# One hybrid decoder layer: delta-rule scan, differential attention, window pooling, gated feed-forward

A Trainium2 kernel in Tile, and a series of changes to it. Each change is traced through the code, then its result is given.

The kernel runs one layer over 512 prompt tokens and 64 sample tokens, with features on the 128 partitions and the 576 tokens along the free dimension. Each fp32 weight and activation of the large products is split into a rounded part and a remainder, and three matmuls per 128-row tile and token part build the product in two-bank `psg` tiles, while the smaller products use the four one-bank slots of `psm`. Python generators write the side work, such as decays, scan, attention heads and output rows: `spawn`, `advance` and `skip` resume them by a modelled clock between the matmuls of the main stream. `ordered` keeps the matmuls and transposes in the order in which the code issues them, and the flags in `done` hold a generator back until its inputs have been issued. Semaphores between engines are derived from each tile's accesses, and a tile takes a slot of its tag at its first write and gives it up after its last access.

## The inputs

The reference program's inputs, by name, type and shape:

~~~text
x_prompt: float32 [1, 512, 1024]
x_sample: float32 [1, 64, 1024]
state_delta: float32 [1, 1, 4, 128, 128]
cache_qkv_conv: float32 [1, 1, 3, 1536]
cache_k: float32 [1, 1, 512, 4, 128]
cache_v: float32 [1, 1, 512, 4, 128]
cache_pool: float32 [1, 1, 15, 512]
cache_ffn_conv: float32 [1, 1, 2, 5632]
norm_mix: float32 [1, 1024]
w_in: float32 [1, 1024, 4104]
a_conv_w: float32 [1, 4, 1536]
a_conv_b: float32 [1, 1536]
a_log: float32 [1, 4]
a_dt_bias: float32 [1, 4]
a_norm: float32 [1, 128]
b_lambda: float32 [1, 4, 64]
b_norm: float32 [1, 128]
c_w: float32 [1, 4, 128, 128]
c_scale: float32 [1, 512]
w_out: float32 [1, 1536, 1024]
norm_ffn: float32 [1, 1024]
ffn_up: float32 [1, 1024, 5632]
ffn_conv_w: float32 [1, 3, 5632]
ffn_conv_b: float32 [1, 5632]
ffn_down: float32 [1, 2816, 1024]
norm_final: float32 [1024]
~~~

## The kernel

This version passes the check below. Parts that the changes do not touch are left out, as marked.

~~~python
from contextlib import ExitStack, contextmanager
import numpy as np
import concourse.bass as bass
import concourse.tile as tile
from concourse import mybir
from concourse._compat import with_exitstack
F32 = mybir.dt.float32
F32R = mybir.dt.float32r
AF = mybir.ActivationFunctionType
ALU = mybir.AluOpType
AX = mybir.AxisListType
P = 128
D = 1024
KT = D // P
NP = 512
NS = 64
T = NP + NS
GAP = 3
SO = NP + GAP
TP = SO + P
CUT = 256
WARM = 16
PARTS = (slice(0, CUT), slice(CUT, T))
O0 = 512 - CUT
O1 = O0 + T
EPS = 1e-6
HEADS = 4
DFF = 2816
FT = DFF // P
NEG = -1e30
LAM_INIT = 0.8 - 0.6
WINDOWS = (2, 4, 8, 16)
PARAMS = (
# ... lines 34 to 50 left out
def hybrid_step(ctx: ExitStack, tc: tile.TileContext, I, O):
    nc = tc.nc
    PSUM = bass.MemoryType.PSUM
    const = ctx.enter_context(tc.tile_pool(name="const", bufs=1))
    wp = ctx.enter_context(tc.tile_pool(name="weights", bufs=2))
    act = ctx.enter_context(tc.tile_pool(name="act", bufs=1))
    dram = ctx.enter_context(tc.tile_pool(name="scratch", bufs=1, space=bass.MemoryType.DRAM))
    psg = ctx.enter_context(tc.tile_pool(name="psg", bufs=2, space=PSUM))
    psm = ctx.enter_context(tc.tile_pool(name="psm", bufs=4, space=PSUM))
    clock = [0.0]
    active = []
    done = set()
    def ordered(ins, ns):
        tc.keep_in_program_order(ins)
        clock[0] += ns
    def mm(out, lhsT, rhs, start=True, stop=True):
        n = 1
        for d in rhs.shape[1:]:
            n *= d
        ordered(nc.tensor.matmul(out, lhsT=lhsT, rhs=rhs, start=start, stop=stop),
                n / 2.4 if rhs.dtype == F32R else max(54, n / 0.6))
    def transpose(out, in_, identity):
        ordered(nc.tensor.transpose(out=out, in_=in_, identity=identity), 107)
    def spawn(gen, delay=0):
        active.append([clock[0] + delay, gen])
    def advance():
        while True:
            due = [c for c in active if c[0] <= clock[0]]
            if not due:
                return
            c = min(due, key=lambda c: c[0])
            try:
                wait = next(c[1])
                c[0] = clock[0] + wait
            except StopIteration:
                active.remove(c)
    def skip():
        clock[0] = max(clock[0], min(c[0] for c in active))
        advance()
    def drive(stream):
        for blocked in stream:
            if blocked:
                skip()
            else:
                advance()
    def after(flag):
        while flag not in done:
            yield True
    def until(test):
        while not test():
            yield 300
    def bank(name="m"):
        return psm.tile([P, 512], F32, name="m")
    NSLOT = 8
    def act_tile():
        return act.tile([P, T], F32R, name="a", bufs=NSLOT)
    w_in, w_out = I["w_in"], I["w_out"]
# ... lines 108 to 131 left out
    def fetch_weight():
        raw = wp.tile([P, 8, P], F32, name="w_raw")
        src = next(sources)
        kt = src.shape[1]
        nc.sync.dma_start(raw[:, :kt], src)
        return raw[:, :kt]
    def split_weight(raw):
        kt = raw.shape[1]
        hi = wp.tile([P, 8, P], F32R, name="w_hi")
        lo = wp.tile([P, 8, P], F32R, name="w_lo")
        nc.scalar.copy(hi[:, :kt], raw)
        last_split[0] = nc.vector.tensor_sub(lo[:, :kt], raw, hi[:, :kt].bitcast(F32)).ins
        return [(hi[:, k], lo[:, k]) for k in range(kt)]
    def load_weight():
        if left[0]:
            left[0] -= 1
            loaded.append(split_weight(pending.pop() if pending else fetch_weight()))
            if left[0] > 4:
                pending.append(fetch_weight())
    def weights():
        if not loaded:
            load_weight()
        ws = loaded.pop(0)
        load_weight()
        return ws
    def gemm(xs):
        ps = psg.tile([P, 1024], F32, name="g")
# ... lines 159 to 169 left out
        return ps
    def accumulate(ps, ws, xs, start, stop):
        for k, ((wh, wl), (xh, xl)) in enumerate(zip(ws, xs)):
            for i, (w, x) in enumerate(((wh, xh), (wh, xl), (wl, xh))):
                for r in PARTS:
                    mm(ps[:, O0:O1][:, r], w, x[:, r], start=start and k + i == 0,
                       stop=stop and k == len(ws) - 1 and i == 2)
                yield False
    def gemm_part(ps, ws, xs, k, r):
        (wh, wl), (xh, xl) = ws[k], xs[k]
        for i, (w, x) in enumerate(((wh, xh), (wh, xl), (wl, xh))):
            mm(ps[:, O0:O1][:, r], w, x[:, r], start=k + i == 0, stop=k == KT - 1 and i == 2)
    def over_tokens(out, r5, pool, stacked=None):
        dg = []
        for c in range(5):
            n = P if c < 4 else NS
            dg.append(pool.tile([P, P], F32, name="dg", bufs=5))
            nc.vector.tensor_scalar_mul(dg[c][:n, :n], ident[:n, :n], r5[:n, c:c + 1])
        yield 2000
        pa, pb = bank(), bank()
        for c in range(5):
            n = P if c < 4 else NS
            mm(pa[:, c * P:(c + 1) * P] if c < 4 else pb[:, :n], ones[:n], dg[c][:n, :n])
        if stacked is not None:
            for m in range(2):
                mm(pb[64 * m:64 * m + 64, 64:65], ident[:NS, :NS], r5[:NS, 4:5])
        nc.scalar.copy(out[:, :NP], pa)
        nc.scalar.copy(out[:, NP:], pb[:, :NS])
        if stacked is not None:
            nc.vector.tensor_copy(stacked, pb[:, 64:65])
    cst = const.tile([P, 4 * P + 64 + 8 + 64], F32, name="cst")
    ones = const.tile([P, P], F32, name="ones")
    par = const.tile([P, 512], F32, name="par")
    epst = const.tile([P, 20], F32, name="mhalf")
# ... lines 204 to 211 left out
    for nm, n in PARAMS:
        off[nm] = o
        o += n
    def col(nm, i):
        return par[:, off[nm] + i:off[nm] + i + 1]
    def rsqrt(out, x, bias=0.0):
        if bias:
            nc.gpsimd.tensor_scalar_add(out, x, bias)
            x = out
        nc.gpsimd.tensor_tensor(out, x, epst[:x.shape[0], :x.shape[1]], op=ALU.pow)
    x1_d = dram.tile([P, KT, T], F32, name="x1_d")
    x2_d = dram.tile([P, KT, T], F32, name="x2_d")
    def wide_pair():
        return [act.tile([P, KT, T], F32R, name="wide", bufs=2) for _ in range(2)]
# ... lines 226 to 228 left out
    ab = abstack.enter_context(tc.tile_pool(name="ab", bufs=1, side="right", reuse_waits="tile"))
    wab = ab.tile([P, KT, P], F32R, name="wab")
    nc.gpsimd.memset(wab.bitcast(F32), 0.0)
    vec = ab.tile([P, 264], F32, name="vec")
    wab_raw = ab.tile([P, KT, 8], F32, name="wab_raw")
    startstack = ExitStack()
    sp = startstack.enter_context(tc.tile_pool(name="start", bufs=1, side="right", reuse_waits="tile"))
    xs = [sp.tile([P, 2, T], F32, name=f"x{j}") for j in range(KT // 2)]
    raws = []
    def load_first(queue, parts):
        for w in range(2):
            if len(raws) <= w:
                raws.append((wp.tile([P, 8, P], F32, name="w_raw"), next(sources)))
            raw, src = raws[w]
            queue.dma_start(raw[:, parts], src[:, parts])
# ... lines 244 to 255 left out
    pg = psg.tile([P, 1024], F32, name="g")
    def keep_warm(n):
        for _ in range(n):
            mm(pg[:, 512:640], ones, ones)
    keep_warm(WARM)
    rstd1 = const.tile([P, T], F32, name="rstd1")
    r5 = const.tile([P, 5], F32, name="r5")
    nc.vector.memset(r5, 1.0)
    qscale = const.tile([P, 5], F32, name="qscale")
    qneg = const.tile([P, 5], F32, name="qneg")
    last_lo = [None]
    def token_sums(sq, r5):
        pss = bank()
        for c in range(5):
            n = P if c < 4 else NS
            mm(pss[:n, c:c + 1], sq[:, c * P:c * P + n], ones[:, 0:1])
        nc.vector.tensor_scalar(r5[:, :4], pss[:, :4], 1.0 / D, EPS, op0=ALU.mult, op1=ALU.add)
        nc.vector.tensor_scalar(r5[:NS, 4:5], pss[:NS, 4:5], 1.0 / D, EPS, op0=ALU.mult, op1=ALU.add)
        rsqrt(r5, r5)
    def first_products():
        his = [wp.tile([P, 8, P], F32R, name="w_hi") for _ in range(2)]
        los = [wp.tile([P, 8, P], F32R, name="w_lo") for _ in range(2)]
        def split_first(r):
            for w in range(2):
                tc.keep_in_program_order(nc.scalar.copy(his[w][:, r], raws[w][0][:, r]))
                nc.vector.tensor_sub(los[w][:, r], raws[w][0][:, r], his[w][:, r].bitcast(F32))
        ps = [psg.tile([P, 1024], F32, name="g") for _ in range(2)]
        total = sp.tile([P, T], F32, name="total")
        def add_squares(j):
            sq = sp.tile([P, 2, T], F32, name="sq", bufs=2)
            tc.keep_in_program_order(nc.scalar.activation(sq.rearrange("p k t -> p (k t)"),
                                                          xs[j].rearrange("p k t -> p (k t)"), AF.Square))
            if j == 0:
                nc.vector.tensor_add(total, sq[:, 0], sq[:, 1])
            else:
                for k in range(2):
                    nc.vector.tensor_add(total, total, sq[:, k])
        for j in range(KT // 2):
            for k in (2 * j, 2 * j + 1):
                x = xs[j][:, k % 2]
                hi, lo = hmix[k]
                tc.keep_in_program_order(nc.scalar.activation(hi, x, AF.Identity, scale=col("norm_mix", k)))
                last_lo[0] = nc.vector.scalar_tensor_tensor(lo, x, col("norm_mix", k), hi.bitcast(F32),
                                                            op0=ALU.mult, op1=ALU.subtract).ins
                if k < 2:
                    split_first((slice(0, 2), slice(2, 8))[k])
                for w in range(2):
                    for i, (a, b) in enumerate(((his, hi), (his, lo), (los, hi))):
                        for r in PARTS:
                            mm(ps[w][:, O0:O1][:, r], a[w][:, k], b[:, r], start=k + i == 0,
                               stop=k == KT - 1 and i == 2)
            if j:
                add_squares(j - 1)
        add_squares(KT // 2 - 1)
        for p in ps:
            yield p
        with tc.issue_after(last_lo[0]):
            nc.vector.tensor_scalar_mul(ah, par[:, oq:oq + 60], 0.5)
            ab_ps = decay_products()
        decay_products_of(ab_ps, range(KT))
        load_weight()
        spawn(scales(total, decay_rows(ab_ps)), 600)
    def scales(total, abT):
        token_sums(total, r5)
        yield 300
        chain = decays(abT)
        wait = next(chain)
        spawn(chain, wait)
        scale = over_tokens(rstd1, r5, sp, qscale[:, 4:5])
        next(scale)
# ... lines 326 to 334 left out
    def finish_start():
        yield from until(lambda: "decays" in done)
        startstack.close()
        abstack.close()
        done.add("start")
    oq = off["a_conv_w"]
    ah = const.tile([P, 60], F32, name="ah")
    ahw = ah[:, :48].rearrange("p (j t) -> p j t", j=4)
    fw = par[:, off["ffn_conv_w"]:][:, :132].rearrange("p (j t) -> p j t", j=3)
    fcor = const.tile([P, 2 * FT, 2], F32, name="fcor")
    def conv_history():
        cache = par[:, off["cache_ffn_conv"]:][:, :88].rearrange("p (j t) -> p j t", j=2)
        tmp = const.tile([P, 2 * FT], F32, name="fcor_t")
        nc.vector.tensor_mul(fcor[:, :, 0], cache[:, 0], fw[:, 0])
        nc.vector.tensor_mul(tmp, cache[:, 1], fw[:, 1])
        nc.vector.tensor_add(fcor[:, :, 0], fcor[:, :, 0], tmp)
        nc.vector.tensor_mul(fcor[:, :, 1], cache[:, 1], fw[:, 0])
    an_h = const.tile([P, 1], F32, name="an_h")
    bn_s = const.tile([P, 1], F32, name="bn_s")
    mixed = {}
    early, early_ps = [], []
    gt = const.tile([P, 5, HEADS], F32, name="gt")
    eb1 = const.tile([P, 5, HEADS], F32, name="eb1")
    dec = const.tile([P, 3, 5, HEADS], F32, name="dec")
    lam = const.tile([P, 4], F32, name="lam")
    coef = const.tile([P, 1], F32, name="coef")
    ngam = const.tile([P, 5, HEADS], F32, name="ngam")
    gsum = const.tile([P, 5, HEADS], F32, name="gsum")
    gsum_d = dram.tile([20, P], F32, name="gsum_d")
# ... lines 364 to 368 left out
    def decay_products():
        nc.vector.tensor_copy(wab[:, :, 0:8], wab_raw)
        nc.vector.tensor_sub(wab[:, :, 32:40], wab_raw, wab[:, :, 0:8].bitcast(F32))
        return [bank() for _ in PARTS]
    def decay_products_of(ps, ks):
        for k in ks:
            for i in range(2):
                for q, r in zip(ps, PARTS):
                    mm(q[:, :r.stop - r.start], wab[:, k], hmix[k][i][:, r],
                       start=k + i == 0, stop=k == KT - 1 and i == 1)
    def decay_rows(ps):
        abT = ab.tile([40, TP], F32, name="abT")
        nc.vector.memset(abT[:, T:], 0.0)
        for q, r in zip(ps, PARTS):
            nc.scalar.copy(abT[:, r], q[:40, :r.stop - r.start])
        return abT
    def lambdas():
        lprod = ab.tile([P, 2, 64], F32, name="lprod")
# ... lines 387 to 392 left out
        nc.vector.tensor_copy(coef[64:], nlam[64:])
        nc.vector.tensor_copy(qscale[:, :4], r5[:, :4])
        nc.vector.tensor_scalar_mul(qneg, qscale, -0.125)
        nc.vector.tensor_scalar_mul(qscale, qscale, 0.125)
        nc.vector.tensor_scalar_mul(an_h, col("a_norm", 0), 0.5)
        nc.vector.tensor_scalar_mul(bn_s, col("b_norm", 0), 1.0 - LAM_INIT)
        conv_history()
    def decays(abT):
        pt = bank()
        for c in range(5):
            mm(pt[:, c * 8:(c + 1) * 8], abT[:, c * P:(c + 1) * P], e40[:40])
        abt = ab.tile([P, 5, 8], F32, name="abt")
        nc.vector.tensor_mul(abt, pt[:, :40].rearrange("p (c e) -> p c e", c=5),
                             r5.unsqueeze(2).broadcast_to([P, 5, 8]))
        y = ab.tile([P, 5, HEADS], F32, name="y")
        nc.vector.tensor_add(y, abt[:, :, 0:4],
                             dtb.rearrange("p (o h) -> p o h", o=1).broadcast_to([P, 5, HEADS]))
        nc.scalar.activation(eb1, abt[:, :, 4:8], AF.Exp, scale=-1.0)
        nc.vector.tensor_scalar_add(eb1, eb1, 1.0)
        t1 = ab.tile([P, 5, HEADS], F32, name="t1")
        t2 = ab.tile([P, 5, HEADS], F32, name="t2")
        z = ab.tile([P, 5, HEADS], F32, name="z")
        z2 = ab.tile([P, 5, HEADS], F32, name="z2")
        nc.vector.scalar_tensor_tensor(t1, y, -1.0, y, op0=ALU.mult, op1=ALU.min)
        nc.scalar.activation(t1, t1, AF.Exp)
        nc.vector.tensor_scalar_add(t2, t1, 2.0)
        nc.vector.reciprocal(t2, t2)
        nc.vector.tensor_mul(z, t1, t2)
        nc.vector.tensor_mul(z2, z, z)
        nc.vector.tensor_scalar_mul(t1, z2, 1.0 / 17)
        for d in (15, 13, 11, 9, 7, 5, 3):
            nc.vector.scalar_tensor_tensor(t1, t1, 1.0 / d, z2, op0=ALU.add, op1=ALU.mult)
        nc.vector.tensor_scalar(t1, t1, 1.0, 2.0, op0=ALU.add, op1=ALU.mult)
        nc.vector.tensor_mul(t1, t1, z)
        nc.vector.scalar_tensor_tensor(t1, y, 0.0, t1, op0=ALU.max, op1=ALU.add)
        ea = ab.tile([P, HEADS], F32, name="ea")
        nc.scalar.activation(ea, alog, AF.Exp)
        nc.vector.scalar_tensor_tensor(gt, t1, -1.0,
                                       ea.rearrange("p (o h) -> p o h", o=1).broadcast_to([P, 5, HEADS]),
                                       op0=ALU.mult, op1=ALU.mult)
        last_gt[0] = nc.vector.memset(gt[64:, 4], 0.0).ins
        yield 7500
        pt = bank()
        gflat = gt.rearrange("p c h -> p (c h)")
        mm(pt[:, 0:20], tri, gflat)
        mm(pt[:, 20:40], strict, gflat)
        mm(pt[:, 40:60], ones, gflat)
        mm(pt[:20, 64:192], gflat, tri)
        nc.scalar.activation(dec.rearrange("p a c h -> p (a c h)"), pt[:, :60], AF.Exp)
        nc.vector.tensor_copy(gsum.rearrange("p c h -> p (c h)"), pt[:, :20])
        grow = ab.tile([20, P], F32, name="grow")
        nc.vector.tensor_copy(grow, pt[:20, 64:192])
        nc.sync.dma_start(gsum_d, grow)
        nc.vector.tensor_scalar_mul(ngam, gam, -1.0)
        done.add("decays")
    cout = const.tile([P, 2, 3, 12], F32, name="cout")
    with ExitStack() as ctx2:
        dp = ctx2.enter_context(tc.tile_pool(name="proj", bufs=1, reuse_waits="tile"))
        L = 15 + NP + 15 + NS
        def kq_tile():
            return dp.tile([P, 2, TP], F32, name="kq", bufs=6)
        def v_tile():
            return dp.tile([P, TP], F32, name="vT", bufs=3)
        def wide_tmp():
            return dp.tile([P, L], F32, name="tmp", bufs=3)
        kq, vT = {}, {}
        blk_d = dram.tile([80, 1024], F32, name="blk")
        inv_d = dram.tile([80, 1024], F32, name="inv")
        hist = par[:, off["cache_qkv_conv"]:][:, :36].rearrange("p (j t) -> p j t", j=3)
        def conv_rows(t, dst, ps, scaled=True):
            n = SO + NS
            u = wide_tmp()[:, :GAP + n]
# ... lines 465 to 476 left out
            def finish():
                for to, _, by in parts:
                    nc.vector.tensor_mul(to, to, by)
                return conv_taps(t, dst, u)
            unscaled.append(finish)
        def conv_taps(t, dst, u):
            n = SO + NS
            c = dst[:, :n]
# ... lines 485 to 496 left out
        def front(h):
            kT, qT = kq[h][:, 0], kq[h][:, 1]
            st = dq.tile([P, 2, 5], F32, name="st", bufs=4)
            kt = dq.tile([P, 5, P], F32, name="kt", bufs=4)
            vs = dq.tile([P, 5, P], F32, name="vs", bufs=4)
            p5 = bank()
            def tokens(src, ps, i):
                parts = []
                for c in range(5):
                    x = ps[:, c * P:(c + 1) * P] if c < 4 else p5[:, i * P:(i + 1) * P]
                    transpose(x, src[:, starts[c]:starts[c] + P], ident)
                    parts.append(x)
                return parts
            sums = dq.tile([P, 5, P], F32, name="XT", bufs=4)
# ... lines 511 to 519 left out
            root = dq.tile([P, 5], F32, name="root", bufs=2)
            rsqrt(root, st[:, 0])
            nc.vector.tensor_mul(root, root, st[:, 0])
            w = dq.tile([P, 5], F32, name="w", bufs=2)
            nc.vector.tensor_mul(w, st[:, 0], eb1[:, :, h])
            nc.vector.reciprocal(w, w)
            wt = dq.tile([P, 5], F32, name="wt", bufs=2)
# ... lines 527 to 529 left out
            for dst, ps, sc in ((kt, pk, wt), (vs, pv, root)):
                for c in range(5):
                    nc.scalar.activation(dst[:, c], ps[c], AF.Copy, scale=sc[:, c:c + 1])
            U = dq.tile([P, 5, 2, P], F32, name="U", bufs=4)
            nc.gpsimd.memset(U[:, 4, :, NS:], 0.0)
            for c in range(5):
                yield 600
                n = P if c < 4 else NS
                r = slice(starts[c], starts[c] + n)
                kk = bank()[:, :2 * n].rearrange("p (i t) -> p i t", i=2)
                mm(kk, kT[:, starts[c]:starts[c] + P], kq[h][:, :, r])
                Dm = dq.tile([P, P], F32, name="tq", bufs=2)[:, :n]
                nc.vector.scalar_tensor_tensor(Dm, sums[:, c, :n], gsum[:, c, h:h + 1], mneg[:, :n],
                                               op0=ALU.subtract, op1=ALU.add)
                nc.scalar.activation(Dm, Dm, AF.Exp)
                nc.vector.scalar_tensor_tensor(U[:, c, :, :n], kk, w[:, c:c + 1],
                                               Dm.unsqueeze(1).broadcast_to([P, 2, n]), op0=ALU.mult, op1=ALU.mult)
            blk = blk_d[20 * h:20 * h + 20]
            for i in range(4):
# ... lines 549 to 576 left out
        def gates():
            yield from until(lambda: "inverted" in done)
            for h in range(HEADS):
                yield from until(lambda: h in zs)
                e = wide_tmp()[:, :T]
                nc.scalar.activation(e, zs[h], AF.Tanh, scale=0.5)
                with tc.issue_after(last_inv[0]):
                    nc.vector.scalar_tensor_tensor(zs[h], e, 1.0, zs[h], op0=ALU.add, op1=ALU.mult)
                yield 1380
            done.add("gates")
        def levels(pair, inv):
            def neg(out, x):
                nc.scalar.activation(out, x, AF.Copy, scale=-1.0)
            lo, hi = slice(0, 32), slice(32, 64)
            lo2, hi2 = slice(64, 96), slice(96, 128)
            for j, f in enumerate(pair):
                Xc = f["Xc"] = dq.tile([P, 5, 32], F32, name="Xc", bufs=2)
                XTc = dq.tile([P, 5, 32], F32, name="XTc")
                XT = f["T"] = dq.tile([P, 5, P], F32, name="XT", bufs=4)
                X64 = f["X64"] = dq.tile([P, 4, 64], F32, name="X64", bufs=2)
# ... lines 597 to 606 left out
            for f in pair:
# ... lines 608 to 613 left out
                Y = f["Y"] = dq.tile([P, 5, 32], F32, name="Y", bufs=2)
# ... lines 615 to 617 left out
            for f in pair:
                XT, Y = f["T"], f["Y"]
# ... lines 620 to 636 left out
            for f in pair:
                XT = f["T"]
# ... lines 639 to 642 left out
        def scan(c):
            n = P if c < 4 else NS
            heads = [fs[h] for h in range(HEADS)]
            for f in heads:
                if c == 4:
                    f["o"] = f["K"]
                    f["sso"] = dq.tile([P, 5], F32, name="sso", bufs=4)
                    nc.vector.memset(f["sso"], 0.0)
                    S = dq.tile([P, P], F32, name="S", bufs=8)
# ... lines 652 to 657 left out
            for f in heads:
# ... lines 659 to 661 left out
                else:
                    mm(f["pa"][:n, 0:P], kq[f["h"]][:, 0, starts[c]:starts[c] + n], f["S"])
                    f["R"] = dq.tile([P, P], F32, name="R", bufs=4)
# ... lines 665 to 667 left out
            for f in heads:
                mm(f["pa"][:n, P:2 * P], f["T"][:n, c, :n], f["R"][:n])
                f["e"] = dq.tile([P, P], F32, name="e", bufs=4)
# ... lines 671 to 676 left out
            for f in heads:
                mm(f["pa"][:, 2 * P:3 * P], f["kt"][:n, c], f["e"][:n])
                Sn = dq.tile([P, P], F32, name="S", bufs=8)
# ... lines 680 to 687 left out
            for f in heads:
# ... lines 689 to 691 left out
                else:
                    tq = dq.tile([P, P], F32, name="tq", bufs=2)
                    nc.scalar.activation(tq[:n], f["pa"][:n, 0:P], AF.Copy, scale=gam[:n, c, f["h"]:f["h"] + 1])
                    nc.vector.tensor_add(oraw[:n, c], tq[:n], f["pa"][:n, 3 * P:4 * P])
                tq = dq.tile([P, P], F32, name="tq", bufs=2)
# ... lines 697 to 703 left out
        def delta_out(f):
            h, oraw, sso, st = f["h"], f["o"], f["sso"], f["st"]
            nc.vector.tensor_scalar_mul(st[:, 1], st[:, 1], EPS * P)
            nc.vector.scalar_tensor_tensor(sso, sso, 1.0 / P, st[:, 1], op0=ALU.mult, op1=ALU.add)
            sc = dq.tile([P, 5], F32, name="osc", bufs=2)
            rsqrt(sc, sso)
            for c in range(5):
                n = P if c < 4 else NS
                nc.vector.tensor_scalar_mul(oraw[:n, c], oraw[:n, c], sc[:n, c:c + 1])
            yield 2500
            pp, p5 = bank(), bank()
            for c in range(5):
                n = P if c < 4 else NS
                transpose(pp[:, c * P:(c + 1) * P] if c < 4 else p5[:, :n], oraw[:n, c], ident[:n, :n])
            z = zs[h]
            nc.vector.scalar_tensor_tensor(z[:, :NP], pp, an_h, z[:, :NP], op0=ALU.mult, op1=ALU.mult)
            nc.vector.scalar_tensor_tensor(z[:, NP:], p5[:, :NS], an_h, z[:, NP:], op0=ALU.mult, op1=ALU.mult)
            pair = kq_tile().bitcast(F32R)
            hi, lo = pair[:, 0, :T], pair[:, 1, :T]
# ... lines 723 to 739 left out
        pout = const.tile([P, 2, 15, 4], F32, name="pout")
        pooled = []
        def pool_rows(g):
            ps = yield from gemm(hmix)
            xp = dp.tile([P, L], F32, name="xp", bufs=4)
# ... lines 745 to 752 left out
        def windows():
            yield from until(lambda: "gates" in done)
            for g in range(4):
# ... lines 756 to 766 left out
                fix = dp.tile([P, 16], F32, name="fix", bufs=2)
# ... lines 768 to 797 left out
        def attention():
            ap = astack.enter_context(tc.tile_pool(name="attn", bufs=2, reuse_waits="tile"))
            pools["attn"] = ap
            flight = [0]
            def value_rows(srcT, h):
                pp, p5 = bank(), bank()
                for c in range(5):
                    n = P if c < 4 else NS
                    transpose(pp[:, c * P:(c + 1) * P] if c < 4 else p5[:NS, :P], srcT[:, c * P:c * P + n], ident)
                sb = ap.tile([P, 5, P], F32, name="v_out", bufs=3)
                nc.vector.tensor_mul(sb[:, :4], pp.rearrange("p (c d) -> p c d", c=4),
                                     r5[:, :4].unsqueeze(2).broadcast_to([P, 4, P]))
                nc.vector.tensor_scalar_mul(sb[:NS, 4], p5[:NS, :P], r5[:NS, 4:5])
                nc.sync.dma_start(O["p_v"][h], sb[:, :4])
                nc.sync.dma_start(O["s_v"][h], sb[:NS, 4])
                return sb
            def cached(h):
                ckT = ap.tile([P, NP], F32, name="ckT")
                nc.sync.dma_start(ckT, I["cache_k"][h])
                cv = ap.tile([P, 4, P], F32, name="cv", bufs=3)
                nc.sync.dma_start(cv, I["cache_v"][h])
                return ckT, cv
            def scores_sample(a):
                qT, kT, ckT = a["qT"], a["kT"], a["ckT"]
                pm, pn = bank(), bank()
                for m in range(2):
                    r = slice(64 * m, 64 * m + 64)
                    mm(pm[r], qT[r, NP:T], ckT[r])
                    mm(pn[r, :NS], qT[r, NP:T], kT[r, NP:T])
                mx = ap.tile([P, 4], F32, name="mx")
                nc.vector.reduce_max(mx[:, 0:1], pm, axis=AX.X)
                nc.vector.reduce_max(mx[:, 1:2], pn[:, :NS], axis=AX.X)
                nc.vector.tensor_max(mx[:, 0:1], mx[:, 0:1], mx[:, 1:2])
                nc.vector.tensor_mul(mx[:, 0:1], mx[:, 0:1], qneg[:, 4:5])
                pr = ap.tile([P, T], F32, name="pr")
                nc.scalar.activation(pr[:, :NP], pm, AF.Exp, scale=qscale[:, 4:5], bias=mx[:, 0:1], accum_out=mx[:, 2:3])
                nc.scalar.activation(pr[:, NP:], pn[:, :NS], AF.Exp, scale=qscale[:, 4:5], bias=mx[:, 0:1],
                                     accum_out=mx[:, 3:4])
                nc.vector.tensor_add(mx[:, 2:3], mx[:, 2:3], mx[:, 3:4])
                nc.vector.reciprocal(mx[:, 2:3], mx[:, 2:3])
                nc.vector.tensor_mul(mx[:, 2:3], mx[:, 2:3], coef)
                ew = ap.tile([P, 64], F32, name="ew")
                nc.vector.tensor_scalar_mul(ew, stack2, mx[:, 2:3])
                return pr, ew
            def values_sample(a, pr, ew):
                pw = bank()
                for c in range(5):
                    n = P if c < 4 else NS
                    mm(pw[:n, c * 64:(c + 1) * 64], pr[:, c * P:c * P + n], ew)
                wt = ap.tile([P, 5, 64], F32, name="wts")
                nc.scalar.copy(wt[:, :4], pw[:, :256].rearrange("p (c q) -> p c q", c=4))
                nc.scalar.copy(wt[:NS, 4], pw[:NS, 256:320])
                yield 2400
                po = pw
                for c in range(5):
                    n = P if c < 4 else NS
                    mm(po[:NS, :P], wt[:n, c], a["cv"][:, c] if c < 4 else a["v"][:NS, 4], start=c == 0, stop=c == 4)
                nc.vector.tensor_copy(a["o"][:NS, 4], po[:NS, :P])
                junk = ap.tile([P, P], F32, name="junk")
                nc.scalar.activation(junk[:NS], a["o"][:NS, 4], AF.Square, accum_out=a["ss"][:NS, 4:5])
                a["left"] -= 1
                flight[0] -= 1
            def scores(a, j):
                nk = (j + 1) * P
                st = ap.tile([P, 4], F32, name="stat", bufs=4)
                pr = []
                maps = [bank()[:, :nk], bank()[:, :nk]]
                for m in range(2):
                    r = slice(64 * m, 64 * m + 64)
                    mm(maps[m], a["qT"][r, j * P:(j + 1) * P], a["kT"][r, :nk])
                for m in range(2):
                    nc.vector.memset(maps[m][:64, nk - 64:], NEG)
                    nc.vector.reduce_max(st[:, m:m + 1], maps[m], axis=AX.X)
                nc.vector.tensor_scalar_mul(st[:, :2], st[:, :2], qneg[:, j:j + 1])
                for m in range(2):
                    p_m = ap.tile([P, NP], F32, name=f"p{m}", bufs=3)
                    nc.scalar.activation(p_m[:, :nk], maps[m], AF.Exp, scale=qscale[:, j:j + 1], bias=st[:, m:m + 1],
                                         accum_out=st[:, 2 + m:3 + m])
                    pr.append(p_m)
                nc.vector.tensor_copy(a["l1"][:, j:j + 1], st[:, 2:3])
                nc.vector.reciprocal(st[:, 3:4], st[:, 3:4])
                nc.vector.scalar_tensor_tensor(st[:, 3:4], st[:, 3:4], nlam, st[:, 2:3], op0=ALU.mult, op1=ALU.mult)
                nc.vector.scalar_tensor_tensor(pr[0][:, :nk], pr[1][:, :nk], st[:, 3:4], pr[0][:, :nk],
                                               op0=ALU.mult, op1=ALU.add)
                return pr[0]
            def values(a, j, pr):
                nk = (j + 1) * P
                pw = bank()
                for c in range(j + 1):
                    transpose(pw[:, c * P:(c + 1) * P], pr[:, c * P:(c + 1) * P], ident)
                wt = ap.tile([P, NP], F32, name="wt")
                nc.scalar.copy(wt[:, :nk], pw[:, :nk])
                yield 400 + nk
                po = pw
                for c in range(j + 1):
                    mm(po[:, :P], wt[:, c * P:(c + 1) * P], a["v"][:, c], start=c == 0, stop=c == j)
                nc.vector.tensor_copy(a["o"][:, j], po[:, :P])
                junk = ap.tile([P, P], F32, name="junk")
                nc.scalar.activation(junk, a["o"][:, j], AF.Square, accum_out=a["ss"][:, j:j + 1])
                a["left"] -= 1
                flight[0] -= 1
            def attn_out(a):
                yield from until(lambda: a["left"] == 0 and "pooled" in done)
                h, oatt, l1s, sso = a["h"], a["o"], a["l1"], a["ss"]
                nc.vector.tensor_mul(l1s, l1s, l1s)
                nc.vector.tensor_scalar_mul(l1s, l1s, EPS)
                nc.vector.scalar_tensor_tensor(sso, sso, 1.0 / P, l1s, op0=ALU.mult, op1=ALU.add)
                sc = ap.tile([P, 5], F32, name="osc")
                rsqrt(sc, sso)
                for c in range(5):
                    n = P if c < 4 else NS
                    nc.vector.tensor_scalar_mul(oatt[:n, c], oatt[:n, c], sc[:n, c:c + 1])
                yield 3500
                pp, p5 = bank(), bank()
                for c in range(5):
                    n = P if c < 4 else NS
                    transpose(pp[:, c * P:(c + 1) * P] if c < 4 else p5[:, :n], oatt[:n, c], ident[:n, :n])
                hi, lo = mixed[4 + h]
                for ps, x, y in ((pp, 0, NP), (p5[:, :NS], NP, T)):
                    nc.scalar.activation(hi[:, x:y], ps, AF.Identity, scale=bn_s)
                    nc.vector.scalar_tensor_tensor(lo[:, x:y], ps, bn_s, hi[:, x:y].bitcast(F32),
                                                   op0=ALU.mult, op1=ALU.subtract)
                done.add(f"out{h}")
            nxt = cached(0)
            yield 3000
            for h in range(HEADS):
                yield from until(lambda: h in aq)
                ckT, cv = nxt
                kT, qT, vf = aq[h]
                nc.sync.dma_start(O["k"][h], kT[:, :T])
                if h < HEADS - 1:
# ... lines 929 to 933 left out
                a["o"] = ap.tile([P, 5, P], F32, name="oatt", bufs=4)
                a["l1"] = ap.tile([P, 5], F32, name="l1s", bufs=4)
                a["ss"] = ap.tile([P, 5], F32, name="sso", bufs=4)
                nc.vector.memset(a["ss"], 0.0)
                nc.vector.memset(a["l1"], 1.0)
                flight[0] += 1
                spawn(values_sample(a, *scores_sample(a)), 6600)
                yield 1500
                for j in (3, 2, 1, 0):
                    yield from until(lambda: flight[0] < 3)
                    flight[0] += 1
                    spawn(values(a, j, scores(a, j)), 2800 + (j + 1) * 450)
                    yield 2700 + (j + 1) * 300
                spawn(attn_out(a), 0)
        zs, fs, pools = {}, {}, {}
        def own_weight(src):
            raw = wp.tile([P, 8, P], F32, name="w_raw")[:, :4]
            nc.sync.dma_start(raw, src)
            hi, lo = (act_tile()[:, :512].rearrange("p (k m) -> p k m", m=P) for _ in range(2))
            nc.scalar.copy(hi, raw)
            nc.vector.tensor_sub(lo, raw, hi.bitcast(F32))
            return [(hi[:, k], lo[:, k]) for k in range(4)]
        def projections():
            nonlocal dq
            for h in range(HEADS):
                kq[h], vT[h] = kq_tile(), v_tile()
                first = first_products() if h == 0 else None
                for i, t in enumerate((4 + h, h, 8 + h)):
# ... lines 962 to 969 left out
                    if h == 1 and i == 0:
                        yield from after("start")
                        dq = dstack.enter_context(tc.tile_pool(name="delta", bufs=1, reuse_waits="tile"))
# ... lines 973 to 996 left out
            for m in range(KT):
                if m == 0:
                    ws, ps = weights(), psg.tile([P, 1024], F32, name="g")
                    for g in range(4):
                        hi, lo = mixed[8 + g]
                        pc = psg.tile([P, 1024], F32, name="g")
# ... lines 1003 to 1013 left out
                xr = pools["attn"].tile([P, T], F32, name="xr")
# ... lines 1015 to 1020 left out
            for m in range(2):
                early_ps.append(psg.tile([P, 1024], F32, name="g"))
# ... lines 1023 to 1027 left out
    with tc.tile_pool(name="ffn", bufs=1, reuse_waits="tile") as fp:
        h2, hid = [], []
        rstd = fp.tile([P, T], F32, name="rstd")
        fout = fp.tile([P, 2, 2, 2 * FT], F32, name="fout")
        fstack = ExitStack()
        def wide_slot(i):
            return fp.tile([P, T], F32R, name=f"w{i}")
        def token_scale(squares):
# ... lines 1036 to 1040 left out
            r5 = fp.tile([P, 5], F32, name="r5")
            nc.vector.memset(r5, 1.0)
            token_sums(sq, r5)
            yield from over_tokens(rstd, r5, fp)
            done.add("rstd")
        def token_rows(m, xr, chunks):
            pp, p5 = bank(), bank() if 4 in chunks else None
            where = {c: (pp[:, c * P:(c + 1) * P], P) if c < 4 else (p5[:NS, :P], NS) for c in chunks}
            for c, (src, n) in where.items():
                transpose(src, xr[:, c * P:c * P + n], ident)
            for c, (src, n) in where.items():
                junk = op["fin"].tile([P, P], F32, name="junk", bufs=2)
                nc.scalar.activation(junk[:n], src, AF.Square, scale=D ** -0.5, accum_out=op["part"][:n, c, m:m + 1])
                nc.vector.tensor_mul(op["yt"][c][m // 4][:n, (m % 4) * P:(m % 4 + 1) * P], src,
                                     op["nf"][:n, m * P:(m + 1) * P])
            return
            yield
        def last_rows(xr, chunks):
            yield from token_rows(KT - 1, xr, chunks)
            part = op["part"]
            for c in chunks:
                n = P if c < 4 else NS
                yt = op["yt"][c]
                ssf = op["fin"].tile([P, 2], F32, name="ssf", bufs=2)
                nc.vector.tensor_add(ssf[:n, 0:1], part[:n, c, KT - 1:], op["sums"][:n, c:c + 1])
                rsqrt(ssf[:n, 1:2], ssf[:n, 0:1])
                dst = O["y_prompt"][c * P:(c + 1) * P] if c < 4 else O["y_sample"]
                nc.vector.tensor_scalar_mul(yt[0][:n], yt[0][:n], ssf[:n, 1:2])
                nc.scalar.activation(yt[1][:n], yt[1][:n], AF.Copy, scale=ssf[:n, 1:2])
                for s, queue in enumerate((nc.sync, nc.scalar)):
                    queue.dma_start(dst[:, s * 512:(s + 1) * 512], yt[s][:n])
        def last_weights():
            tags = [("t", 16)] * 6 + [("u", 2)] * 2 + [("c", 3)] * 2 + [("s", 2)] * 2
            ws = []
            for a in range(0, FT, 8):
                kt = min(8, FT - a)
                raw = wp.tile([P, 8, P], F32, name="w_raw")
                nc.sync.dma_start(raw[:, :kt], I["ffn_down"][KT - 1, :, a:a + kt])
                for b in range(0, kt, 4):
                    n = min(4, kt - b)
                    hi, lo = (fp.tile([P, T], F32R, name=nm, bufs=bufs)[:, :n * P].rearrange("p (k m) -> p k m", m=P)
# ... lines 1082 to 1087 left out
        def feed_forward():
            squares = []
            for m in range(KT):
# ... lines 1091 to 1099 left out
                hi = fp.tile([P, T], F32R, name="t", bufs=16)
                lo = fp.tile([P, T], F32R, name="t", bufs=16)
# ... lines 1102 to 1108 left out
            def conv(t, ps):
                u = fp.tile([P, T], F32, name="u", bufs=2)
                nc.vector.tensor_mul(u, ps[:, O0:O1], rstd)
                c = fp.tile([P, T], F32, name="c", bufs=3)
# ... lines 1113 to 1123 left out
            for f in range(FT):
# ... lines 1125 to 1134 left out
                s = fp.tile([P, T], F32, name="s", bufs=2)
# ... lines 1136 to 1148 left out
            fin = op["fin"] = fstack.enter_context(tc.tile_pool(name="fin", bufs=1, reuse_waits="tile"))
            op["nf"] = fin.tile([P, D], F32, name="nf")
            nc.sync.dma_start(op["nf"], I["norm_final"].partition_broadcast(P))
            op["yt"] = [[fp.tile([P, T], F32R, name="t", bufs=16).bitcast(F32)[:, :512] for _ in range(2)]
                        for c in range(5)]
            op["part"] = fin.tile([P, 5, KT], F32, name="part")
            op["sums"] = fin.tile([P, 5], F32, name="sums")
            nc.vector.memset(op["part"], 0.0)
            for m in range(KT - 1):
# ... lines 1158 to 1160 left out
                xr = fin.tile([P, T], F32, name="xr", bufs=2)
# ... lines 1162 to 1166 left out
            xr = fin.tile([P, T], F32, name="xr", bufs=2)
            nc.sync.dma_start(xr, x2_d[:, KT - 1])
            for x, y, chunks in ((2 * P, T, (2, 3, 4)), (0, 2 * P, (0, 1))):
                ps = bank()[:, :y - x]
                for i, ((wh, wl), (xh, xl)) in enumerate(zip(ws, hid)):
                    for j, (w, h) in enumerate(((wh, xh), (wh, xl), (wl, xh))):
                        mm(ps, w, h[:, x:y], start=i + j == 0, stop=i == FT - 1 and j == 2)
                        yield False
                    if chunks[0] == 2 and i == 12:
                        nc.vector.reduce_sum(op["sums"], op["part"], axis=AX.X)
                        nc.vector.tensor_scalar_add(op["sums"], op["sums"], EPS)
                nc.vector.tensor_add(xr[:, x:y], xr[:, x:y], ps)
                spawn(last_rows(xr, chunks), 1000)
        drive(feed_forward())
        while active:
            skip()
        fstack.close()
_OUTS = (
    ("y_prompt", (NP, D)), ("y_sample", (NS, D)), ("p_delta", (HEADS, P, P)), ("s_delta", (HEADS, P, P)),
    ("conv", (P, 2, 3, 12)), ("k", (HEADS, P, T)), ("p_v", (HEADS, P, 4, P)), ("s_v", (HEADS, NS, P)),
    ("pool", (P, 2, 15, 4)), ("ffn", (P, 2, 2, 2 * FT)),
)
OUT_K = (0, 1, 2, 3, 8, 9, 10, 11, 4, 5, 6, 7)
def _feeds(inputs):
    def get(nm, *shape):
        return np.asarray(inputs[nm]).reshape(shape)
    def tiles(w):
        k, m = w.shape
        return w.reshape(k // P, P, m // P, P).transpose(2, 1, 0, 3)
# ... lines 1196 to 1215 left out
def _returned(o):
    def rows(a):
        return a.transpose(1, 2, 3, 0).reshape(a.shape[1], a.shape[2], -1)
    conv, pool, ffn = (rows(o[nm]) for nm in ("conv", "pool", "ffn"))
    k = o["k"].transpose(2, 0, 1)
    v = o["p_v"].transpose(2, 1, 0, 3).reshape(NP, HEADS, P)
    out = (o["y_prompt"][None], o["y_sample"][None], o["p_delta"], o["s_delta"], conv[0], conv[1], k[:NP], k[NP:],
           v, o["s_v"].transpose(1, 0, 2), pool[0], pool[1], ffn[0], ffn[1])
    return tuple(np.ascontiguousarray(a if i < 2 else a[None, None]) for i, a in enumerate(out))
def kernel(**inputs):
# ... lines 1226 to 1231 left out
    for nm, a in feeds.items():
        arrays[f"in_{nm}_dram"] = a
        ins[nm] = nc.dram_tensor(f"in_{nm}_dram", a.shape, mybir.dt.from_np(a.dtype), kind="ExternalInput").ap()
    for nm, shape in _OUTS:
        outs[nm] = nc.dram_tensor(f"out_{nm}_dram", shape, F32, kind="ExternalOutput").ap()
# ... lines 1237 to 1241 left out
~~~

## The check

Each version is built for the chip and then run in the instruction-level simulator with its race detector on. The run must end, and the outputs must be finite and agree with the reference within bounds. A version can fail by a data race (a PSUM bank conflict among them), a semaphore race, a deadlock, NaN or inf, wrong values, a read of memory that it has not written, or a refusal by the build. The simulator fills memory that was never written with NaN and refuses most reads of bytes that still belong to an earlier tile. Tile gives a tile its slot at its first write; tiles of one tag take their slots in the order in which the code first writes them, while other ready work may be reordered; a deadlock over slots is found when the kernel is built.

## Change 1, to the kernel above

~~~diff
--- before.py
+++ after.py
@@ -19,7 +19,7 @@
 SO = NP + GAP
 TP = SO + P
 CUT = 256
-WARM = 16
+WARM = 12
 PARTS = (slice(0, CUT), slice(CUT, T))
 O0 = 512 - CUT
 O1 = O0 + T
@@ -275,10 +275,20 @@
     def first_products():
         his = [wp.tile([P, 8, P], F32R, name="w_hi") for _ in range(2)]
         los = [wp.tile([P, 8, P], F32R, name="w_lo") for _ in range(2)]
-        def split_first(r):
-            for w in range(2):
-                tc.keep_in_program_order(nc.scalar.copy(his[w][:, r], raws[w][0][:, r]))
-                nc.vector.tensor_sub(los[w][:, r], raws[w][0][:, r], his[w][:, r].bitcast(F32))
+        def split_first(w, r):
+            tc.keep_in_program_order(nc.scalar.copy(his[w][:, r], raws[w][0][:, r]))
+            nc.vector.tensor_sub(los[w][:, r], raws[w][0][:, r], his[w][:, r].bitcast(F32))
+        def scaled_rows(k):
+            x = xs[k // 2][:, k % 2]
+            hi, lo = hmix[k]
+            tc.keep_in_program_order(nc.scalar.activation(hi, x, AF.Identity, scale=col("norm_mix", k)))
+            last_lo[0] = nc.vector.scalar_tensor_tensor(lo, x, col("norm_mix", k), hi.bitcast(F32),
+                                                        op0=ALU.mult, op1=ALU.subtract).ins
+        def products(w, k):
+            hi, lo = hmix[k]
+            for i, (a, b) in enumerate(((his, hi), (los, hi), (his, lo))):
+                for r in PARTS:
+                    mm(ps[w][:, O0:O1][:, r], a[w][:, k], b[:, r], start=k + i == 0, stop=k == KT - 1 and i == 2)
         ps = [psg.tile([P, 1024], F32, name="g") for _ in range(2)]
         total = sp.tile([P, T], F32, name="total")
         def add_squares(j):
@@ -290,22 +300,26 @@
             else:
                 for k in range(2):
                     nc.vector.tensor_add(total, total, sq[:, k])
-        for j in range(KT // 2):
-            for k in (2 * j, 2 * j + 1):
-                x = xs[j][:, k % 2]
-                hi, lo = hmix[k]
-                tc.keep_in_program_order(nc.scalar.activation(hi, x, AF.Identity, scale=col("norm_mix", k)))
-                last_lo[0] = nc.vector.scalar_tensor_tensor(lo, x, col("norm_mix", k), hi.bitcast(F32),
-                                                            op0=ALU.mult, op1=ALU.subtract).ins
-                if k < 2:
-                    split_first((slice(0, 2), slice(2, 8))[k])
-                for w in range(2):
-                    for i, (a, b) in enumerate(((his, hi), (his, lo), (los, hi))):
-                        for r in PARTS:
-                            mm(ps[w][:, O0:O1][:, r], a[w][:, k], b[:, r], start=k + i == 0,
-                               stop=k == KT - 1 and i == 2)
-            if j:
-                add_squares(j - 1)
+        scaled_rows(0)
+        split_first(0, slice(0, 2))
+        scaled_rows(1)
+        split_first(1, slice(0, 2))
+        for w in range(2):
+            for k in range(2):
+                products(w, k)
+        split_first(0, slice(2, 4))
+        scaled_rows(2)
+        split_first(1, slice(2, 4))
+        scaled_rows(3)
+        for w in range(2):
+            split_first(w, slice(4, 8))
+        for k in range(2, KT):
+            if k >= 4:
+                scaled_rows(k)
+            for w in range(2):
+                products(w, k)
+            if k % 2:
+                add_squares((k - 3) // 2)
         add_squares(KT // 2 - 1)
         for p in ps:
             yield p
@@ -1055,6 +1069,30 @@
                                      op["nf"][:n, m * P:(m + 1) * P])
             return
             yield
+        def end_rows(xr):
+            nf, part = op["nf"][:, (KT - 1) * P:], op["part"]
+            src = [bank()[:, :P] for _ in range(2)]
+            for c in range(2):
+                transpose(src[c], xr[:, c * P:(c + 1) * P], ident)
+            for c in range(2):
+                junk = op["fin"].tile([P, P], F32, name="junk", bufs=2)
+                nc.scalar.activation(junk, src[c], AF.Square, scale=D ** -0.5, accum_out=part[:, c, KT - 1:])
+                nc.vector.tensor_mul(op["yt"][1 - c][1][:, 384:], src[1 - c], nf)
+            for c in range(2):
+                y0, y1 = op["yt"][c]
+                ssf = op["fin"].tile([P, 2], F32, name="ssf", bufs=2)
+                nc.vector.tensor_add(ssf[:, 0:1], part[:, c, KT - 1:], op["sums"][:, c:c + 1])
+                rsqrt(ssf[:, 1:2], ssf[:, 0:1])
+                h = 512 if c == 0 else 256
+                nc.vector.tensor_scalar_mul(y0, y0, ssf[:, 1:2])
+                nc.scalar.activation(y1[:, :h], y1[:, :h], AF.Copy, scale=ssf[:, 1:2])
+                if c:
+                    nc.vector.tensor_scalar_mul(y1[:, h:], y1[:, h:], ssf[:, 1:2])
+                dst = O["y_prompt"][c * P:(c + 1) * P]
+                nc.sync.dma_start(dst[:, :512], y0)
+                nc.scalar.dma_start(dst[:, 512:], y1) if c else nc.sync.dma_start(dst[:, 512:], y1)
+            return
+            yield
         def last_rows(xr, chunks):
             yield from token_rows(KT - 1, xr, chunks)
             part = op["part"]
@@ -1175,8 +1213,14 @@
                     if chunks[0] == 2 and i == 12:
                         nc.vector.reduce_sum(op["sums"], op["part"], axis=AX.X)
                         nc.vector.tensor_scalar_add(op["sums"], op["sums"], EPS)
-                nc.vector.tensor_add(xr[:, x:y], xr[:, x:y], ps)
-                spawn(last_rows(xr, chunks), 1000)
+                if x:
+                    nc.vector.tensor_add(xr[:, x:y], xr[:, x:y], ps)
+                    spawn(last_rows(xr, chunks), 1000)
+                else:
+                    for c in range(2):
+                        r = slice(c * P, c * P + P)
+                        nc.vector.tensor_add(xr[:, r], xr[:, r], ps[:, r])
+                    spawn(end_rows(xr), 0)
         drive(feed_forward())
         while active:
             skip()
~~~

The change cuts WARM to 12, reorders the splits, scalings and matmuls of first_products, and finishes the last two prompt chunks in a new end_rows. Two things are to be checked: whether every slice of his, los and hmix is written before products reads it, with each ps group started once, and whether end_rows fills, scales once and stores every column of yt for both chunks.

`split_first(0, slice(0, 2))`, `split_first(1, slice(0, 2))`, `scaled_rows(0)` and `scaled_rows(1)` all stand before the first `products` loop, which reads only k = 0 and 1. The slices 2:4 and 4:8 of both weights and the rows 2 and 3 are written before `for k in range(2, KT)`, and rows 4 to 7 by `scaled_rows(k)` just above their `products`. `start=k + i == 0` is true once per `w` and part. The parts fill columns 256 to 511 and 512 to 831 of `ps`, so they lie in different 2 KiB banks and neither start touches the other group. Every read follows its write.

In `end_rows`, index `1 - c` fills columns 384 to 511 of `yt[1][1]` and then `yt[0][1]`, before any scaling. The columns before them come from `token_rows` for the smaller `m`, as before the change. `y0` is scaled whole on the vector engine. For c = 0, `h` is 512 and the activation covers all of `y1`. For c = 1 the activation covers 256 columns and the vector engine the other 256. Each chunk then stores `dst[:, :512]` and `dst[:, 512:]` once, so all 1024 columns leave scaled once.

Verdict: it passes the check.

Result: the version passed the check.

## Change 2, on top of change 1

~~~diff
--- before.py
+++ after.py
@@ -894,6 +894,48 @@
                 nc.vector.scalar_tensor_tensor(pr[0][:, :nk], pr[1][:, :nk], st[:, 3:4], pr[0][:, :nk],
                                                op0=ALU.mult, op1=ALU.add)
                 return pr[0]
+            def scores_low(a):
+                st = ap.tile([P, 3, 2], F32, name="statl", bufs=2)
+                maps = [bank()[:, :3 * P] for _ in range(2)]
+                blocks = ((1, slice(0, 2 * P)), (0, slice(2 * P, 3 * P)))
+                for j, cols in blocks:
+                    for m in range(2):
+                        r = slice(64 * m, 64 * m + 64)
+                        mm(maps[m][:, cols], a["qT"][r, j * P:(j + 1) * P], a["kT"][r, :(j + 1) * P])
+                for m in range(2):
+                    nc.vector.memset(maps[m].rearrange("p (b k) -> p b k", b=3)[:64, 1:, 64:], NEG)
+                    for j, cols in blocks:
+                        nc.vector.reduce_max(st[:, m, j:j + 1], maps[m][:, cols], axis=AX.X)
+                    nc.vector.tensor_mul(st[:, m], st[:, m], qneg[:, :2])
+                l1 = a["l1"][:, :2]
+                pr = [ap.tile([P, NP], F32, name=f"p{m}", bufs=3) for m in range(2)]
+                for m in range(2):
+                    for j, cols in blocks:
+                        total = l1[:, j:j + 1] if m == 0 else st[:, 2, j:j + 1]
+                        nc.scalar.activation(pr[m][:, cols], maps[m][:, cols], AF.Exp, scale=qscale[:, j:j + 1],
+                                             bias=st[:, m, j:j + 1], accum_out=total)
+                nc.vector.reciprocal(st[:, 2], st[:, 2])
+                nc.vector.scalar_tensor_tensor(st[:, 2], st[:, 2], nlam, l1, op0=ALU.mult, op1=ALU.mult)
+                for j, cols in blocks:
+                    nc.vector.scalar_tensor_tensor(pr[0][:, cols], pr[1][:, cols], st[:, 2, j:j + 1], pr[0][:, cols],
+                                                   op0=ALU.mult, op1=ALU.add)
+                return pr[0]
+            def values_low(a, pr):
+                pw = bank()
+                for c in range(3):
+                    transpose(pw[:, c * P:(c + 1) * P], pr[:, c * P:(c + 1) * P], ident)
+                wt = ap.tile([P, NP], F32, name="wt")
+                nc.scalar.copy(wt[:, :3 * P], pw[:, :3 * P])
+                yield 850
+                mm(pw[:, :P], wt[:, 2 * P:3 * P], a["v"][:, 0])
+                for c in range(2):
+                    mm(pw[:, P:2 * P], wt[:, c * P:(c + 1) * P], a["v"][:, c], start=c == 0, stop=c == 1)
+                nc.vector.tensor_copy(a["o"][:, :2], pw[:, :2 * P].rearrange("p (j d) -> p j d", j=2))
+                for j in range(2):
+                    junk = ap.tile([P, P], F32, name="junk")
+                    nc.scalar.activation(junk, a["o"][:, j], AF.Square, accum_out=a["ss"][:, j:j + 1])
+                a["left"] -= 2
+                flight[0] -= 1
             def values(a, j, pr):
                 nk = (j + 1) * P
                 pw = bank()
@@ -921,16 +963,20 @@
                 for c in range(5):
                     n = P if c < 4 else NS
                     nc.vector.tensor_scalar_mul(oatt[:n, c], oatt[:n, c], sc[:n, c:c + 1])
-                yield 3500
-                pp, p5 = bank(), bank()
-                for c in range(5):
-                    n = P if c < 4 else NS
-                    transpose(pp[:, c * P:(c + 1) * P] if c < 4 else p5[:, :n], oatt[:n, c], ident[:n, :n])
+                yield 3500 if h == HEADS - 1 else 4800
                 hi, lo = mixed[4 + h]
-                for ps, x, y in ((pp, 0, NP), (p5[:, :NS], NP, T)):
+                for chunks in (range(4), (4,)):
+                    pp = bank()
+                    for c in chunks:
+                        n = P if c < 4 else NS
+                        transpose(pp[:, c % 4 * P:c % 4 * P + n], oatt[:n, c], ident[:n, :n])
+                    x, y = (0, NP) if len(chunks) == 4 else (NP, T)
+                    ps = pp[:, :y - x]
                     nc.scalar.activation(hi[:, x:y], ps, AF.Identity, scale=bn_s)
                     nc.vector.scalar_tensor_tensor(lo[:, x:y], ps, bn_s, hi[:, x:y].bitcast(F32),
                                                    op0=ALU.mult, op1=ALU.subtract)
+                    if len(chunks) == 4 and h < HEADS - 1:
+                        yield 2400
                 done.add(f"out{h}")
             nxt = cached(0)
             yield 3000
@@ -953,11 +999,15 @@
                 flight[0] += 1
                 spawn(values_sample(a, *scores_sample(a)), 6600)
                 yield 1500
-                for j in (3, 2, 1, 0):
+                for j in (3, 2):
                     yield from until(lambda: flight[0] < 3)
                     flight[0] += 1
                     spawn(values(a, j, scores(a, j)), 2800 + (j + 1) * 450)
                     yield 2700 + (j + 1) * 300
+                yield from until(lambda: flight[0] < 3)
+                flight[0] += 1
+                spawn(values_low(a, scores_low(a)), 5300)
+                yield 4500
                 spawn(attn_out(a), 0)
         zs, fs, pools = {}, {}, {}
         def own_weight(src):
~~~

The change handles query blocks 1 and 0 together in scores_low and values_low, and makes attn_out transpose in two steps with a new delay between them. Two things are to be checked: whether both halves of mixed[4 + h] are written in every head before any reader is issued, and whether the mask, sums and matmul groups of both blocks stay in their own columns of maps and pw.

The loop `for chunks in (range(4), (4,))` writes columns 0:512 of `hi` and `lo`, then 512:576. Heads 0 to 2 pause at `yield 2400` between the two passes, and head 3 runs straight through. `done.add(f"out{h}")` stands behind the loop, so a reader held by that flag is issued after both parts in every head. `a["left"]` still falls by five per head: one for each of j = 3 and 2, two in `values_low`, one in `values_sample`.

In each bank of `maps`, block 1 owns columns 0:256 and block 0 owns 256:384. The mask `[:64, 1:, 64:]` covers 192:256 and 320:384, the last 64 keys of each. Row tiles 0 and 64 write different banks. The sums go to `l1[:, j:j + 1]` for map 0 and `st[:, 2, j:j + 1]` for map 1.

In `values_low`, block 0 is one finished matmul in `pw[:, :P]` before block 1 starts in `pw[:, P:2 * P]`. The Trainium skill's page "PSUM — Partial Sum Buffer" says a start clears the bank's written-bits and not its data, so block 0's result stays. The `until(lambda: flight[0] < 3)` before `scores_low` leaves at most two `pw`, so its two maps find their slots among the four of `psm`.

Verdict: it passes the check.

Result: the version passed the check.

## Change 3, on top of change 2

~~~diff
--- before.py
+++ after.py
@@ -975,8 +975,6 @@
                     nc.scalar.activation(hi[:, x:y], ps, AF.Identity, scale=bn_s)
                     nc.vector.scalar_tensor_tensor(lo[:, x:y], ps, bn_s, hi[:, x:y].bitcast(F32),
                                                    op0=ALU.mult, op1=ALU.subtract)
-                    if len(chunks) == 4 and h < HEADS - 1:
-                        yield 2400
                 done.add(f"out{h}")
             nxt = cached(0)
             yield 3000
~~~

The change removes the 2400 wait between the two transpose steps of attn_out, so both steps are issued together for every head. Two things are to be checked: whether both bank() tiles of attn_out can get psm slots without needing a pw whose last mm comes later in the kept order, and whether mixed[4 + h] is complete before any reader passes out{h}.

Each pass of `attn_out` calls `pp = bank()`, issues its transposes, and then only `nc.scalar.activation` and `nc.vector.scalar_tensor_tensor` read the tile. Its release needs no later matmul, so one slot can serve both passes in turn. The tiles that do need a later `mm` are the `pw` that `values`, `values_low` and `values_sample` hold across a yield, and `flight` counts those generators. `until(lambda: flight[0] < 3)` stands before j = 3, j = 2 and `values_low`. The sample's unguarded `flight[0] += 1` comes after the previous head's `yield 4500`, when that head's sample and j = 3 have finished and at most j = 2 and `values_low` remain. That makes three `pw` in four `psm` slots, and the fourth carries `pp`.

Columns 0:512 of `hi` and `lo` are issued in the first pass and 512:576 in the second, now within one resume for every head. In the version it starts from, head 3 already ran so, because of `h < HEADS - 1`. `done.add(f"out{h}")` still follows the loop, so a reader passing that flag comes after both parts.

Verdict: it passes the check.

Result: the version passed the check.
